# A change to a kernel

A Trainium2 kernel in raw Bass. Each change is traced through the code before it is run; then its result is given, and at the end why.

## The inputs

From the reference program:

~~~python
D_MODEL = 1024
BATCH = 1
SEQ = 512
DEPTH = 2
DEC_BATCH = 8
DEC_SEQ = 16
PAST_LEN = 256
CHUNK = 64
N_EVEN = (DEPTH + 1) // 2
N_ODD = DEPTH // 2
POOL_WINDOWS = (2, 4, 8, 16)
N_POOL_GROUPS = len(POOL_WINDOWS)
D_POOL = D_MODEL // 2
POOL_GROUP = D_POOL // N_POOL_GROUPS
POOL_HIST = max(POOL_WINDOWS) - 1
SG_CHUNK = 128
D_SG = D_MODEL // 2
SG_HEADS = 4
SG_HEAD = D_SG // SG_HEADS
D_IN_EVEN = D_POOL + 2 * D_SG
GLA_HEADS = 4
GLA_DK = D_MODEL // 2 // GLA_HEADS
GLA_DV = D_MODEL // GLA_HEADS
GLA_GATE_RANK = 16
GLA_TAU = 16.0
D_QK = GLA_HEADS * GLA_DK
D_V = GLA_HEADS * GLA_DV
D_IN_ODD = 2 * D_QK + 2 * D_V + GLA_GATE_RANK
D_FF = -(-8 * D_MODEL // (3 * 256)) * 256
EPS = 1e-6
kernel_name = "streaming_pool_sgmlp_gla_hybrid_step"
_drawn_inputs = setup_inputs
def setup_inputs(seed: int = 0) -> dict:
    key = jax.random.key(seed)
    ks = jax.random.split(key, 32)
    nrm = lambda k, shape, s: jax.random.normal(k, shape, jnp.float32) * s
    gain = lambda k, shape: 1.0 + 0.05 * jax.random.normal(k, shape, jnp.float32)
    return {
        'x_prompt': nrm(ks[0], (BATCH, SEQ, D_MODEL), 1.0),
        'x_sample': nrm(ks[1], (DEC_BATCH, DEC_SEQ, D_MODEL), 1.0),
        'state_pool': nrm(ks[2], (N_EVEN, DEC_BATCH, POOL_HIST, D_POOL), 1.0),
        'state_gla': nrm(ks[3], (N_ODD, DEC_BATCH, GLA_HEADS, GLA_DK, GLA_DV), 1.0),
        'pre_mix_g': gain(ks[4], (DEPTH, D_MODEL)),
        'post_mix_g': gain(ks[5], (DEPTH, D_MODEL)),
        'pre_ffn_g': gain(ks[6], (DEPTH, D_MODEL)),
        'post_ffn_g': gain(ks[7], (DEPTH, D_MODEL)),
        'w_in_even': nrm(ks[8], (N_EVEN, D_MODEL, D_IN_EVEN), D_MODEL ** -0.5),
        'w_pool': nrm(ks[9], (N_EVEN, N_POOL_GROUPS, POOL_GROUP, POOL_GROUP), POOL_GROUP ** -0.5),
        'pool_scale': 1.0 + 0.1 * jax.random.normal(ks[10], (N_EVEN, D_POOL), jnp.float32),
        'ln_v_g': gain(ks[11], (N_EVEN, D_SG)),
        'ln_v_b': nrm(ks[12], (N_EVEN, D_SG), 0.02),
        'w_s': nrm(ks[13], (N_EVEN, SG_HEADS, SG_CHUNK, SG_CHUNK), SG_CHUNK ** -0.5),
        'b_s': 1.0 + 0.1 * jax.random.normal(ks[14], (N_EVEN, SG_HEADS, SG_CHUNK), jnp.float32),
        'w_out_even': nrm(ks[15], (N_EVEN, D_POOL + D_SG, D_MODEL), (D_POOL + D_SG) ** -0.5),
        'w_in_odd': nrm(ks[16], (N_ODD, D_MODEL, D_IN_ODD), D_MODEL ** -0.5),
        'w_gate2': nrm(ks[17], (N_ODD, GLA_GATE_RANK, D_QK), GLA_GATE_RANK ** -0.5),
        'b_gate': 1.0 + 0.1 * jax.random.normal(ks[18], (N_ODD, D_QK), jnp.float32),
        'g_onorm': gain(ks[19], (N_ODD, D_V)),
        'w_out_odd': nrm(ks[20], (N_ODD, D_V, D_MODEL), D_V ** -0.5),
        'w_ffn_gate': nrm(ks[21], (DEPTH, D_MODEL, D_FF), D_MODEL ** -0.5),
        'w_ffn_up': nrm(ks[22], (DEPTH, D_MODEL, D_FF), D_MODEL ** -0.5),
        'w_ffn_down': nrm(ks[23], (DEPTH, D_FF, D_MODEL), D_FF ** -0.5),
    }
def setup_inputs(seed=0):
    import zlib
    import numpy as np
    out = dict(_drawn_inputs(seed))
    spreads = {}
    factors = {'ln_v_b': 2.879}
    for name, (base, spread) in spreads.items():
        noise = np.random.default_rng([zlib.crc32(name.encode()), seed]).standard_normal(out[name].shape)
        drawn = base * np.exp(spread * noise) if base else spread * noise
        out[name] = __import__('jax').numpy.asarray(drawn.astype(out[name].dtype))
    for name, factor in factors.items():
        out[name] = (out[name] * factor).astype(out[name].dtype)
    return out
~~~

## The kernel

This version passes the check below. Parts that the changes do not touch are left out, as marked.

~~~python
from contextlib import ExitStack
import concourse.bass as bass
import numpy as np
from concourse import mybir
F32 = mybir.dt.float32
F32R = mybir.dt.float32r
U32 = mybir.dt.uint32
ACT = mybir.ActivationFunctionType
ALU = mybir.AluOpType
P = 128
D = 1024
KB = D // P
PROMPT, STREAMS, STEP = 512, 8, 16
T = PROMPT + STREAMS * STEP
TT = T // P
HALF = T // 2
EPS = 1e-6
# ... lines 18 to 20 left out
HEADS, DK, DV = 4, 128, 256
# ... lines 22 to 25 left out
UW = 2 * P
CONSTS = 4 * P + 66
PRE_MIX, POST_MIX, PRE_FFN, POST_FFN, POOL_SCALE, O_NORM, ROWS = 0, 16, 32, 48, 64, 68, 76
U_AU, U_V, U_OUT0, U_FF0 = 0, 4, 6, 10
FF_UNITS = sum(2 * n + 4 for _, n in FF_PARTS)
U_QK = U_FF0 + FF_UNITS
# ... lines 32 to 35 left out
U_FF1 = U_OUT1 + 4
UNITS = U_FF1 + FF_UNITS
G_AU, G_OUT0, G_FF0 = 0, 4, 8
G_QK = G_FF0 + FF_UNITS
G_G = G_QK + 1
G_OUT1 = G_QK + 5
G_FF1 = G_OUT1 + 4
# ... lines 43 to 49 left out
def encoder(nc, a):
    with ExitStack() as ctx:
        base, end = nc.sbuf_base, nc.sbuf_usable_end
        base = (base + 63) // 64 * 64
        def at(name, offset, shape, dt=F32, parts=P):
# ... lines 55 to 70 left out
        xh = at("xh", o_xh, [KB, T], F32R)
        xl = at("xl", o_xl, [KB, T], F32R)
        y = at("y", o_y, [KB, T])
        hh = at("hh", o_hh, [KB, T], F32R)
        hl = at("hl", o_hl, [KB, T], F32R)
        stage = at("stage", o_stage, [2, KB * UW])
        wh = at("wh", o_wh, [2, KB, UW], F32R)
        wl = at("wl", o_wl, [2, KB, UW], F32R)
        rs = at("rs", o_rs, [T])
        sq = at("sq", o_sq, [2, T])
        acc = at("acc", o_acc, [2, T])
# ... lines 82 to 87 stand in the diff
        fix = cst[:, 4 * P:4 * P + 64].rearrange("p (g t) -> p g t", g=4)
        par = cst[:, 4 * P + 64:4 * P + 66]
        ones = at("ones", o_const + 2368, [P])
# ... lines 91 to 93 left out
        ss, ms, rstd = small[:, 0:20], small[:, 20:40], small[:, 40:60]
        minus_half = small[:, 60:80]
        rpre = small[:, 80:85]
# ... lines 97 to 139 left out
        ps = ctx.enter_context(nc.psum_tensor("ps", [P, 8, 512], F32))
        flat = ps[:].rearrange("p b n -> p (b n)")
        def sem(name):
            return ctx.enter_context(nc.semaphore(name))
        w_loaded = [sem("w_loaded0"), sem("w_loaded1")]
        w_hi, w_lo, w_used = sem("w_hi"), sem("w_lo"), sem("w_used")
        acc_empty = sem("acc_empty")
# ... lines 147 to 150 left out
        xh_done, xl_done = sem("xh_done"), sem("xl_done")
        squares, squares_added = sem("squares"), sem("squares_added")
        sums_full, ms_done, rstd_done = sem("sums_full"), sem("ms_done"), sem("rstd_done")
# ... lines 154 to 160 stand in the diff
        x0_sums = sem("x0_sums")
        a_last_done, windows_done, pooled_done, ya_full = sem("a_last_done"), sem("windows_done"), sem("pooled_done"), sem("ya_full")
        u_done, v_full, v_gelu, vms_done = sem("u_done"), sem("v_full"), sem("v_gelu"), sem("vms_done")
# ... lines 164 to 187 left out
        U_QKS = (U_QK, U_QK + 2, U_QK + 3, U_QK + 4)
        G_QKS = (G_QK, G_QK + 2, G_QK + 3, G_QK + 4)
        GATED_BANK = (0, 2, 4, 6, 0, 2, 0, 2)
# ... lines 191 to 202 stand in the diff
        def banks4(g):
            b = 4 * (g % 2)
            return ps[:, b:b + 4, 0:HALF].rearrange("p (m h) n -> p m h n", m=2)
        def span(b, n=T):
            return flat[:, 512 * b:512 * b + n]
        def halved(t):
            return t.rearrange("p (h n) -> p h n", h=2)
        def two(t, k):
            return t[:, bass.ds(k, 2), :].rearrange("p m (h n) -> p m h n", h=2)
        def rs_twice():
            return halved(rs[:]).unsqueeze(1).broadcast_to([P, 2, 2, HALF])
# ... lines 214 to 232 stand in the diff
            def load(u, src, wait=True):
                if wait:
                    sp.wait_ge(w_lo, u - 1)
                src = src.rearrange("(k p) c -> p k c", p=P)
                nk, width = src.shape[1:]
                dst = stage[:, u % 2, 0:nk * width].rearrange("p (k c) -> p k c", c=width)
                sp.dma_start(dst, src).then_inc(w_loaded[u % 2], 16)
            def load_loop(u0, pairs, src):
                with sp.Fori(0, pairs) as i:
                    for j in range(2):
                        u = u0 + j
                        sp.wait_ge(w_lo, i * 2 + (u - 1))
                        dst = stage[:, u % 2, :].rearrange("p (k c) -> p k c", c=UW)
                        s = src(i, j).rearrange("(k p) c -> p k c", p=P)
                        sp.dma_start(dst[:, 0:s.shape[1], :], s).then_inc(w_loaded[u % 2], 16)
# ... lines 248 to 255 left out
            for name in ("pre_mix_g", "post_mix_g", "pre_ffn_g", "post_ffn_g", "pool_scale", "g_onorm"):
                src = a[name].rearrange("l (k p) -> (l k) p", p=P)
# ... lines 258 to 260 left out
            for t in range(TT):
                src = a["x_prompt"][0, tile(t), :] if t < 4 else a["x_sample"].rearrange("b s d -> (b s) d")
# ... lines 263 to 280 left out
            for t in range(TT):
                dst = a["y_prompt"][0, tile(t), :] if t < 4 else a["y_sample"].rearrange("b s d -> (b s) d")
# ... lines 283 to 291 left out
        def _(pe):
# ... lines 293 to 307 left out
            def frames_unit(u, bank, half, wait=None, event=None):
                pe.wait_ge(w_lo, u + 1)
                for t in range(TT):
                    if wait is not None:
                        wait(t)
                    for k in range(KB):
                        for n, (w, mv_) in enumerate(((wh, xh), (wl, xh), (wh, xl))):
                            last = pe.matmul(ps[:, bank[t], half * UW:(half + 1) * UW], mv_[:, k, tile(t)], w[:, u % 2, k, :],
                                             start=(k == 0 and n == 0), stop=(k == KB - 1 and n == 2))
                    if t == TT - 1:
                        last.then_inc(w_used, 1)
                    elif event is not None:
                        last.then_inc(event, 1)
            def sum_tiles(bank, src, tiles, first=False):
                for t in tiles:
# ... lines 323 to 334 stand in the diff
                        last = pe.matmul(out[:, m, h, :], w[:, u % 2, k, m * P:(m + 1) * P], mv_[:, k, h * HALF:(h + 1) * HALF],
                                         start=(k == 0 and n == 0), stop=(k == nk - 1 and n == 2))
                return last
            def last_y_unit(u, B, mh, ml, nk):
# ... lines 339 to 390 stand in the diff
                    part(v, out, xh, xl, 1, 1, range(KB), KB).then_inc(w_used, 1)
            def gate_up(u, g, pairs, first):
                with pe.Fori(first, pairs) as i:
                    for j in range(2):
                        unit(u + j, g + j, xh, xl, di=i * 2)
# ... lines 396 to 398 left out
            def ffn(u, g, pair, B):
                for n, (f, pairs) in enumerate(FF_PARTS):
                    gate_up(u, g, pairs, int(n == 0))
                    u, g = u + 2 * pairs, g + 2 * pairs
                    ready = lambda k: hid_ready(pair, k)
# ... lines 404 to 412 left out
            def last_ffn(u, g, pair):
                for n, (f, pairs) in enumerate(FF_PARTS):
                    gate_up(u, g, pairs, int(n == 0))
                    u, g = u + 2 * pairs, g + 2 * pairs
                    nk = 2 * pairs
# ... lines 418 to 467 left out
            def first_unit(h):
                for n, (w, mv_) in enumerate(((wh, xh), (wh, xl), (wl, xh))):
                    if n == 2 and h == 0:
                        pe.wait_ge(w_lo, 1)
# ... lines 472 to 479 left out
            pe.wait_ge(w_hi, 1)
            pe.wait_ge(x0_lo, 3)
            first_unit(0)
            pe.wait_ge(x0_lo, TT)
# ... lines 484 to 490 stand in the diff
                    continue
                pe.wait_ge(w_lo, u + 1)
                if u == 3:
                    pe.wait_ge(acc_empty, u - 1)
                    pe.wait_ge(small_loads, 16 * SMALL_LOADS)
                    for h in range(4):
                        last = pe.transpose(ps[:, 7, h * P:h * P + STREAMS * HIST], hist[0:STREAMS * HIST, tile(h)], ident[0:STREAMS * HIST, 0:STREAMS * HIST])
# ... lines 498 to 500 left out
                if u == 1:
                    pe.wait_ge(rs_done, 1)
# ... lines 503 to 587 left out
            def streams(h):
# ... lines 589 to 597 left out
                for b in range(STREAMS):
                    q = slice(32 * (b // 2), 32 * (b // 2) + 32)
                    last = pe.matmul(out[q, :], qm[:, h, b % 2, q], Ss[:, h % 2, b, :], start=False, stop=(b == STREAMS - 1),
                                     skip_group_check=True)
# ... lines 602 to 680 left out
        def _(dve):
# ... lines 682 to 686 left out
            def lo(u, di=0):
                dve.wait_ge(w_hi, di + (u + 1))
                s = u % 2
                dve.tensor_tensor(wl[:, s].rearrange("p k c -> p (k c)"), stage[:, s, :],
                                  f32(wh[:, s].rearrange("p k c -> p (k c)")), ALU.subtract).then_inc(w_lo, 1)
# ... lines 692 to 770 stand in the diff
                    lo(u + 2, di=i * 2)
                    scaled(two(up, 0), u + 1, g + 1, di=i * 2)
                    dve.wait_ge(silu_done, i + (pair + 1))
                    dve.wait_ge(acc_empty, i * 2 + (g + 2))
                    dve.tensor_tensor(up[:], up[:], gate[:], ALU.mult).then_inc(hid_done, 1)
                    lo(u + 3, di=i * 2)
                    dve.wait_ge(hid_hi, i + (pair + 1))
                    dve.tensor_tensor(hl[:, bass.ds(i * 2, 2), :], up[:], f32(hh[:, bass.ds(i * 2, 2), :]), ALU.subtract).then_inc(hid_lo, 1)
# ... lines 779 to 793 left out
            def y_tile(n, t, cols, add, bank):
                dst = yF[:, t, cols]
                ins = dve.tensor_tensor(dst, dst, ps[:, bank, 0:UW], ALU.add) if add else dve.tensor_copy(dst, ps[:, bank, 0:UW])
                ins.then_inc(y_tile_out, 1)
            def last_ffn(u, g, pair):
# ... lines 799 to 822 left out
                for m in range(4):
                    for t in range(TT):
# ... lines 825 to 833 left out
                        if t == 0:
                            dve.wait_ge(y_tile_sq, 3 * TT)
                            step(dve.tensor_tensor(ss[:, 0:5], ss[:, 0:5], ss[:, 5:10], ALU.add))
                            step(dve.tensor_tensor(ss[:, 0:5], ss[:, 0:5], ss[:, 10:15], ALU.add))
                            step(dve.tensor_scalar(ss[:, 0:5], ss[:, 0:5], 1.0 / D, EPS, ALU.mult, ALU.add))
# ... lines 839 to 841 left out
                        dve.scalar_tensor_tensor(ms[:, t:t + 1], ss[:, 15 + t:16 + t], 1.0 / D, ss[:, t:t + 1], ALU.mult, ALU.add).then_inc(tile_ms, 1)
                    if m == 3:
# ... lines 844 to 851 stand in the diff
            dve.tensor_copy(gains[:], ps[:, 0, 0:ROWS]).then_inc(rows_done, 1)
            dve.wait_ge(rows_done, 1)
            def x0_low(t):
                dve.wait_ge(x0_hi, t + 1)
                dve.tensor_tensor(xl[:, :, tile(t)], xg[:, t % 2], f32(xh[:, :, tile(t)]), ALU.subtract).then_inc(x0_lo, 1)
            for t in range(TT):
# ... lines 858 to 860 left out
                dve.tensor_tensor(xg[:, t % 2], span(4 + 2 * (t % 2), D).rearrange("p (k n) -> p k n", n=P),
                                  gains[:, PRE_MIX:PRE_MIX + KB].unsqueeze(2).broadcast_to([P, KB, P]), ALU.mult).then_inc(xg_done, 1)
                if t:
                    x0_low(t - 1)
# ... lines 865 to 871 stand in the diff
            for u in range(4):
                if u < 2:
                    dve.wait_ge(w_used, u + 1)
                    src = banks4(u)
                    dst = winA[:, 2 * u:2 * u + 2, :]
                    n = PROMPT - HALF
                    dve.tensor_tensor(dst[:, :, 16:16 + HALF], src[:, :, 0, :], rs[:, 0:HALF].unsqueeze(1).broadcast_to([P, 2, HALF]), ALU.mult)
# ... lines 879 to 883 left out
                    last.then_inc(acc_empty, 1)
# ... lines 885 to 900 left out
            for gr, w in enumerate(WINDOWS):
                s = (winB, winC)[gr % 2][:, gr, :]
                own = winA[:, gr, :]
                dve.scalar_tensor_tensor(s[:, 16:16 + PROMPT], s[:, 16:16 + PROMPT], 1.0 / w, own[:, 16:16 + PROMPT], ALU.mult, ALU.subtract).then_inc(pooled_done, 1)
                s, own = (t_[:, 16 + PROMPT:].rearrange("p (b s) -> p b s", s=32)[:, :, 16:] for t_ in (s, own))
# ... lines 906 to 914 left out
            for t in range(TT):
# ... lines 916 to 920 left out
                dve.tensor_tensor(v[:, t, :], v[:, t, :], lng[:], ALU.mult).then_inc(v_gained, 1)
            for gr, b in enumerate((6, 4, 0, 2)):
                dve.wait_ge(xh_done, X_OUT0 + gr + 1)
                dve.scalar_tensor_tensor(xl[:, gr, :], span(b), gain(POOL_SCALE + gr), f32(xh[:, gr, :]), ALU.mult, ALU.subtract).then_inc(xl_done, 1)
            dve.wait_ge(u_done, 2)
            def yb_low(t):
                dve.wait_ge(yb_hi, t + 1)
                dve.tensor_tensor(xl[:, 4:8, tile(t)], uT[:, :, tile(t)], f32(xh[:, 4:8, tile(t)]), ALU.subtract).then_inc(yb_lo, 1)
            for t, b in enumerate((6, 7, 4, 5, 6)):
                dve.wait_ge(yb_full, t + 1)
                step(dve.tensor_tensor(ps[:, b, :], ps[:, b, :], bs[:, int(t == 4), :], ALU.add))
                dve.tensor_tensor(uT[:, :, tile(t)], ps[:, b, :].rearrange("p (h t) -> p h t", h=4), uT[:, :, tile(t)], ALU.mult).then_inc(yb_done, 1)
                if t:
                    yb_low(t - 1)
            yb_low(TT - 1)
# ... lines 936 to 944 stand in the diff
                    lo(u + 2)
                else:
                    dve.wait_ge(w_used, U_G + 1)
                    dve.tensor_tensor(halved(zf[:]), banks4(G_G)[:, 0], halved(rs[:]), ALU.mult).then_inc(acc_empty, 1)
                    lo(U_G + 2)
                if j == 1:
                    for t, b in enumerate((6, 7, 4, 5, 6)):
                        dve.wait_ge(gate_full, t + 1)
                        dve.tensor_tensor(la[:, t, :], ps[:, b, :], bg[:], ALU.add).then_inc(gx_done, 1)
                    dve.wait_ge(gx_done, TT)
                    step(dve.tensor_scalar(lmin[:], la[:], 0.0, None, ALU.min))
                    dve.scalar_tensor_tensor(la[:], lmin[:], -2.0, la[:], ALU.mult, ALU.add).then_inc(gabs_done, 1)
# ... lines 957 to 978 left out
            norms, squared = [0], [0]
# ... lines 980 to 984 left out
            def normed(t, heads):
# ... lines 986 to 989 left out
                cols = slice(c0, c0 + len(heads))
                dve.tensor_scalar(ms[:, cols], ss[:, cols], 1.0 / DV, EPS, ALU.mult, ALU.add).then_inc(o_ms, 1)
                dve.wait_ge(o_rstd, n)
                for h in heads:
                    src = span(3, D)[:, h * DV:(h + 1) * DV] if len(heads) > 1 else ps[:, SO_BANK[h % 2], 0:DV]
# ... lines 995 to 997 left out
            for what, *n in CORE:
# ... lines 999 to 1028 left out
                else:
                    p, t = n
                    for tt in {3: (), 4: (3, 4)}.get(t, (t,)) if p else ():
                        dve.wait_ge(r_done, TT + tt + 1)
                        dve.wait_ge(o_normed, len(_NORMS) if tt > 1 else O_NORMED[tt])
                        dve.tensor_tensor(rg[:, tt, :].rearrange("p (k n) -> p k n", n=P), rg[:, tt, :].rearrange("p (k n) -> p k n", n=P),
                                          qk[:, :, tile(tt)], ALU.mult).then_inc(gated, 1)
                    if t == 3:
                        lo(U_R + 2 * p + 2)
                    elif t == 4 and p == 0:
                        lo(U_R + 3)
            for k in range(KB):
                dve.wait_ge(xh_done, X_OUT1 + k + 1)
# ... lines 1042 to 1048 stand in the diff
        @block.scalar
        def _(act):
            def hi(u, di=0):
                s = u % 2
                n = di * 8 if not isinstance(di, int) else 0
                act.wait_ge(w_loaded[s], n + 16 * (u // 2 + 1))
# ... lines 1055 to 1089 stand in the diff
                    act.wait_ge(acc_empty, i * 2 + (g + 1))
                    act.activation(gate[:], gate[:], ACT.Silu).then_inc(silu_done, 1)
                    hi(u + 3, di=i * 2)
                    act.wait_ge(hid_done, i + (pair + 1))
                    act.activation(hh[:, bass.ds(i * 2, 2), :], up[:], ACT.Copy).then_inc(hid_hi, 1)
            def ffn(u, g, pair, B):
                for n, (f, pairs) in enumerate(FF_PARTS):
# ... lines 1097 to 1160 left out
            for t in range(TT):
                if t < 4:
                    act.wait_ge(v_full, t + 1)
                else:
                    act.wait_ge(w_used, U_V + 2)
                if t >= 2:
                    act.wait_ge(v_normed, t - 1)
                act.activation(gv[:, t % 2, :], ps[:, t, :], ACT.Gelu_apprx_tanh, scale=rpre[:, t:t + 1]).then_inc(v_gelu, 1)
            hi(U_OUT0 + 1)
            for gr, b in enumerate((6, 4, 0, 2)):
                act.wait_ge(ya_full, gr + 1)
                act.activation(xh[:, gr, :], span(b), ACT.Copy, scale=gain(POOL_SCALE + gr)).then_inc(xh_done, 1)
            for t in range(TT):
                act.wait_ge(yb_done, t + 1)
                act.activation(xh[:, 4:8, tile(t)], uT[:, :, tile(t)], ACT.Copy).then_inc(yb_hi, 1)
            act.wait_ge(v_done, TT)
# ... lines 1177 to 1185 stand in the diff
            act.activation(la[:], la[:], ACT.Exp, scale=-1.0).then_inc(act_step, 1)
            act.wait_ge(act_step, 1)
            act.activation(la[:], la[:], ACT.Ln, bias=1.0).then_inc(gln_done, 1)
            hi(U_QK + 5)
            hi(U_QK + 6)
            for h, b in enumerate((4, 6, 0, 2)):
                act.wait_ge(cum_full, h + 1)
                act.activation(cum[:, h, :], span(b), ACT.Copy, scale=1.0 / TAU).then_inc(cum_done, 1)
# ... lines 1194 to 1226 left out
            for what, *n in CORE:
# ... lines 1228 to 1251 left out
                for h in heads:
                    src = ps[:, SO_BANK[h % 2], 0:DV] if what == "streams" else span(3, D)[:, h * DV:(h + 1) * DV]
# ... lines 1254 to 1256 left out
                    act.activation(rs[:, 0:DV], src, ACT.Square, accum_out=ss[:, 4 * t + h:4 * t + h + 1]).then_inc(o_squared, 1)
            for k in range(KB):
                act.wait_ge(gated_full, k + 1)
# ... lines 1260 to 1266 stand in the diff
            steps = [0]
            def step(ins):
# ... lines 1269 to 1286 stand in the diff
            pool.dma_start(cst[:, P:], a["consts"][:, P:]).then_inc(small_loads, 16)
            w_s = a["w_s"][0].rearrange("h t s -> t h s")
# ... lines 1289 to 1293 left out
            pool.dma_start(bs[:, 0, :], a["b_s"][0].rearrange("h t -> (h t)").partition_broadcast(P)).then_inc(small_loads, 16)
            pool.dma_start(wpool[:], a["w_pool"][0].rearrange("g c d -> c g d")).then_inc(small_loads, 16)
# ... lines 1296 to 1302 stand in the diff
                w, s0 = 1 << n, (2 << n) - 1
                step(pool.tensor_tensor(dst[:, n:4, s0:], src[:, n:4, s0:], src[:, n:4, s0 - w:AW - w], ALU.add))
            for gr in range(4):
                s = (winB, winC)[gr % 2][:, gr, 16:32]
                last = pool.tensor_tensor(s, s, fix[:, gr, :], ALU.mult)
            last.then_inc(windows_done, 1)
            for t in range(TT):
                pool.wait_ge(vms_done, t + 1)
                pool.tensor_tensor(vrstd[:, t:t + 1], vms[:, t % 2:t % 2 + 1], minus_half[:, 0:1], ALU.pow).then_inc(vrstd_done, 1)
                if t:
                    pool.wait_ge(v_gained, t)
                    pool.tensor_tensor(v[:, t - 1, :], v[:, t - 1, :], lnb[:], ALU.add).then_inc(v_done, 1)
            pool.wait_ge(v_gained, TT)
            pool.tensor_tensor(v[:, TT - 1, :], v[:, TT - 1, :], lnb[:], ALU.add).then_inc(v_done, 1)
# ... lines 1317 to 1364 left out
            for m in range(3):
                for t in range(TT):
                    pool.wait_ge(y_tile_sq, 5 * m + t + 1)
                    cols = slice(m * UW, (m + 1) * UW)
# ... lines 1369 to 1396 left out
    for name, shape in _OUTS.items():
# ... lines 1398 to 1401 left out
~~~

## The check

Each version is built for the chip and then run in the instruction-level simulator with its race detector on. The run must end, and the outputs must be finite and agree with the reference within bounds. A version can fail by a data race, a semaphore race, a deadlock, NaN or inf, wrong values, a read of memory that it has not written, or a refusal by the build. The simulator fills memory that was never written with NaN and refuses most reads of bytes that still belong to an earlier tile.

## Change 1, to the kernel above

~~~diff
--- before.py
+++ after.py
@@ -82,6 +82,9 @@
         gate = at("gate", o_gate, [2, T])
         up = at("up", o_up, [2, T])
         diag = at("diag", o_diag, [TT, P])
+        HG = 64
+        GROUPS = HALF // HG
+        diag64 = diag[:].rearrange("p t n -> p (t n)")[0:HG, 0:HALF].rearrange("p (t n) -> p t n", n=HG)
         cst = at("cst", o_const, [CONSTS])
         ident = cst[:, 0:P]
         tri = cst[:, P:4 * P].rearrange("p (m t) -> p m t", m=3)
@@ -154,7 +157,7 @@
         diag_done, r_full, rs_done = sem("diag_done"), sem("r_full"), sem("rs_done")
         y_blocks_full, y_stands, y_scaled = sem("y_blocks_full"), sem("y_stands"), sem("y_scaled")
         x_added_dve, x_added_pool = sem("x_added_dve"), sem("x_added_pool")
-        x_squares, x_squares_added = sem("x_squares"), sem("x_squares_added")
+        x_squares, x_squares_first, x_squares_added = sem("x_squares"), sem("x_squares_first"), sem("x_squares_added")
         rows_full, rows_done, x0_full, x0_done = sem("rows_full"), sem("rows_done"), sem("x0_full"), sem("x0_done")
         xg_done, x0_hi, x0_lo = sem("xg_done"), sem("x0_hi"), sem("x0_lo")
         ws_full, ws_done, hist_full, hist_done = sem("ws_full"), sem("ws_done"), sem("hist_full"), sem("hist_done")
@@ -191,12 +194,16 @@
         KT_BANK = (4, 6, 2, 0)
         SO_BANK = (7, 3)
         KV_RING = (1, 2, 5, 6)
-        NORM = {"pre0": 0, "post0": 1, "preF0": 2, "postF0": 3, "pre1": 4, "post1": 5, "preF1": 6}
-        X_OUT0, X_FF0, X_IN1, X_OUT1, X_FF1 = 0, 4, 12, 20, 28
+        PRE0 = 0
+        def post_norm(n, h):
+            return 3 * n + 1 + h
+        def pre_norm(n):
+            return 3 * n + 3
+        X_OUT0, X_FF0, X_IN1, X_OUT1, X_FF1 = 0, 4, 20, 36, 44
         BOUNDS = (
-            dict(n=0, post="post0", pre="preF0", gp=POST_MIX, gq=PRE_FFN, g=G_FF0, x=X_FF0),
-            dict(n=1, post="postF0", pre="pre1", gp=POST_FFN, gq=PRE_MIX + 8, g=G_QK, x=X_IN1),
-            dict(n=2, post="post1", pre="preF1", gp=POST_MIX + 8, gq=PRE_FFN + 8, g=G_FF1, x=X_FF1),
+            dict(n=0, gp=POST_MIX, gq=PRE_FFN, g=G_FF0, x=X_FF0),
+            dict(n=1, gp=POST_FFN, gq=PRE_MIX + 8, g=G_QK, x=X_IN1),
+            dict(n=2, gp=POST_MIX + 8, gq=PRE_FFN + 8, g=G_FF1, x=X_FF1),
         )
         def f32(t):
             return t.bitcast(F32)
@@ -214,19 +221,24 @@
         def tile(t):
             return slice(t * P, (t + 1) * P)
         def norm_banks(g):
-            b = 4 * ((g + 1) % 2)
-            return b, b + 2, b + 3
+            own, other = 4 * (g % 2), 4 * ((g + 1) % 2)
+            return (own + 1, other + 2), (own + 3, other + 3), other + 2, other + 3
         def tile_bank(odd, t):
             return (4 * (G_FF1 % 2) + (5 + t % 3 if odd else t)) % 8
-        ADDED_BY_DVE = (0, 4)
-        def wait_x_added(engine, n, k):
-            if k in ADDED_BY_DVE:
-                engine.wait_ge(x_added_dve, len(ADDED_BY_DVE) * n + ADDED_BY_DVE.index(k) + 1)
-            else:
-                done = sum(j not in ADDED_BY_DVE for j in range(k + 1))
-                engine.wait_ge(x_added_pool, (KB - len(ADDED_BY_DVE)) * n + done)
         def gain(row):
             return gains[:, row:row + 1]
+        def half(t, i):
+            h, k = divmod(i, KB)
+            return t[:, k, h * HALF:(h + 1) * HALF]
+        PIECES = 2 * KB
+        LAG = 3
+        ADDED_BY_DVE = (0, 6)
+        def wait_x_added(engine, n, i):
+            if i in ADDED_BY_DVE:
+                engine.wait_ge(x_added_dve, len(ADDED_BY_DVE) * n + ADDED_BY_DVE.index(i) + 1)
+            else:
+                done = sum(j not in ADDED_BY_DVE for j in range(i + 1))
+                engine.wait_ge(x_added_pool, (PIECES - len(ADDED_BY_DVE)) * n + done)
         block = ctx.enter_context(nc.Block())
         @block.sync
         def _(sp):
@@ -323,12 +335,26 @@
                     last = pe.matmul(ps[:, bank, t:t + 1], src[:, tile(t)], ones[:, 0:1], start=(first and t == 0), stop=True,
                                      skip_group_check=True)
                 return last
-            def spread(name, b):
-                pe.wait_ge(diag_done, NORM[name] + 1)
+            def spread(n, b):
+                pe.wait_ge(diag_done, n + 1)
                 for h in range(2):
                     last = pe.matmul(ps[:, b + h, 0:HALF], ones[:], diag[:].rearrange("p t n -> p (t n)")[:, h * HALF:(h + 1) * HALF],
                                      start=True, stop=True)
                 last.then_inc(r_full, 1)
+            def sum_half(B, h):
+                bank = norm_banks(B["g"])[1][h]
+                pe.wait_ge(squares_added, 5 * B["n"] + 4 + h)
+                pe.wait_ge(squares, 7 * B["n"] + 5 + 2 * h)
+                for n, src in enumerate((acc[:, 0], sq[:, 1])):
+                    for t in range(GROUPS):
+                        c = h * HALF + t * HG
+                        last = pe.matmul(ps[0:HG, bank, t:t + 1], src[:, c:c + HG], ones[:, 0:1], start=(n == 0 and t == 0), stop=True,
+                                         skip_group_check=True)
+                last.then_inc(sums_full, 1)
+            def spread_half(B, h):
+                pe.wait_ge(diag_done, post_norm(B["n"], h) + 1)
+                pe.matmul(ps[:, norm_banks(B["g"])[0][h], 0:HALF], ones[0:HG, :], diag64.rearrange("p t n -> p (t n)"),
+                          start=True, stop=True).then_inc(r_full, 1)
             def part(u, out, mh, ml, m, h, ks, nk):
                 for k in ks:
                     for n, (w, mv_) in enumerate(((wh, mh), (wh, ml), (wl, mh))):
@@ -339,52 +365,54 @@
                 g, out = B["g"] - 1, banks4(B["g"] - 1)
                 pe.wait_ge(w_lo, u + 1)
                 pe.wait_ge(acc_empty, g - 1)
-                for h in range(2):
-                    last = part(u, out, mh, ml, 0, h, range(nk), nk)
-                last.then_inc(y_blocks_full, 1)
-                part(u, out, mh, ml, 1, 0, range(nk), nk).then_inc(y_blocks_full, 1)
-                part(u, out, mh, ml, 1, 1, range(nk), nk).then_inc(w_used, 1)
+                for m, h in ((0, 0), (1, 0), (0, 1)):
+                    part(u, out, mh, ml, m, h, range(nk), nk).then_inc(y_blocks_full, 1)
+                pe.wait_ge(acc_empty, g)
+                sum_half(B, 0)
+                now = min(nk, 6)
+                last = part(u, out, mh, ml, 1, 1, range(now), nk)
+                if now == nk:
+                    last.then_inc(w_used, 1)
+                spread_half(B, 0)
+                if now < nk:
+                    part(u, out, mh, ml, 1, 1, range(now, nk), nk).then_inc(w_used, 1)
             def boundary(B, u, blocks=2):
-                behind, ahead, bank = norm_banks(B["g"])
-                sq_n, g = 6 * B["n"], B["g"]
-                pe.wait_ge(acc_empty, g)
-                pe.wait_ge(squares_added, 4 * (B["n"] + 1))
-                sum_tiles(bank, acc[:, 0], range(TT), first=True)
-                pe.wait_ge(squares, sq_n + 5)
-                sum_tiles(bank, sq[:, 1], range(2))
-                pe.wait_ge(squares, sq_n + 6)
-                sum_tiles(bank, sq[:, 1], range(2, TT)).then_inc(sums_full, 1)
-                spread(B["post"], behind)
+                _, _, ahead, bank = norm_banks(B["g"])
+                g = B["g"]
                 out = banks4(g)
                 pe.wait_ge(w_lo, u + 1)
-                for k in range(KB):
+                for i in range(PIECES):
+                    h, k = divmod(i, KB)
                     for n, (w, mv_, ready) in enumerate(((wh, xh, xh_done), (wl, xh, None), (wh, xl, xl_done))):
                         if ready is not None:
-                            pe.wait_ge(ready, B["x"] + k + 1)
+                            pe.wait_ge(ready, B["x"] + i + 1)
                         for m in range(2):
-                            for h in range(2):
-                                last = pe.matmul(out[:, m, h, :], w[:, u % 2, k, m * P:(m + 1) * P], mv_[:, k, h * HALF:(h + 1) * HALF],
-                                                 start=(k == 0 and n == 0), stop=(k == KB - 1 and n == 2))
+                            last = pe.matmul(out[:, m, h, :], w[:, u % 2, k, m * P:(m + 1) * P], half(mv_, i),
+                                             start=(k == 0 and n == 0), stop=(k == KB - 1 and n == 2))
+                    if i == 1:
+                        pe.wait_ge(acc_empty, g)
+                        sum_half(B, 1)
+                    elif i == 7:
+                        spread_half(B, 1)
                 last.then_inc(w_used, 1)
-                out = banks4(g + 1)
-                pe.wait_ge(w_lo, u + 2)
-                pe.wait_ge(y_scaled, KB * (B["n"] + 1))
-                v = u + 1
-                def first(ks):
-                    for k in ks:
-                        for n, (w, mv_) in enumerate(((wh, xh), (wh, xl), (wl, xh))):
+                out, v = banks4(g + 1), u + 1
+                pe.wait_ge(w_hi, u + 2)
+                def first(passes):
+                    for n, (w, mv_) in passes:
+                        for k in range(KB):
                             wt = w[:, v % 2, k, 0:P] if blocks == 2 else w[:, v % 2, k // 2, (k % 2) * P:(k % 2 + 1) * P]
                             for h in range(2):
                                 last = pe.matmul(out[:, 0, h, :], wt, mv_[:, k, h * HALF:(h + 1) * HALF],
                                                  start=(k == 0 and n == 0), stop=(k == KB - 1 and n == 2))
                     return last
-                first(range(5))
-                pe.wait_ge(x_squares_added, 4 * (B["n"] + 1))
+                first(((0, (wh, xh)), (1, (wh, xl))))
+                pe.wait_ge(x_squares_added, 3 * (B["n"] + 1))
                 sum_tiles(bank, acc[:, 0], range(TT), first=True).then_inc(sums_full, 1)
-                last = first(range(5, KB))
+                pe.wait_ge(w_lo, u + 2)
+                last = first(((2, (wl, xh)),))
                 if blocks == 1:
                     last.then_inc(w_used, 1)
-                spread(B["pre"], ahead)
+                spread(pre_norm(B["n"]), ahead)
                 pe.wait_ge(rs_done, 2 + B["n"])
                 if blocks == 2:
                     part(v, out, xh, xl, 1, 0, range(KB), KB)
@@ -484,7 +512,7 @@
             first_unit(1).then_inc(w_used, 1)
             pe.wait_ge(x0_done, TT)
             pe.wait_ge(consts_set, 2)
-            spread("pre0", 6)
+            spread(PRE0, 6)
             for u in range(1, 4):
                 if u == 2:
                     unit(u, u, xh, xl)
@@ -692,79 +720,96 @@
             def scaled(dst, u, g, di=0):
                 dve.wait_ge(w_used, di + (u + 1))
                 dve.tensor_tensor(dst, banks4(g), rs_twice(), ALU.mult).then_inc(acc_empty, 1)
-            def norm(name, bank, width=D):
-                n = NORM[name]
-                if bank is not None:
+            def norm(n, src, dst, eyes, out):
+                norm_ms(n, src, dst[0])
+                norm_diag(n, dst[1], eyes, out)
+            def norm_ms(n, src, dst):
+                if n == PRE0:
+                    dve.wait_ge(x0_sums, TT)
+                else:
                     dve.wait_ge(sums_full, n)
-                    src = ps[:, bank, 0:TT]
-                else:
-                    dve.wait_ge(x0_sums, TT)
-                    src = ss[:, 0:TT]
-                dve.tensor_scalar(ms[:, 0:TT], src, 1.0 / width, EPS, ALU.mult, ALU.add).then_inc(ms_done, 1)
+                dve.tensor_scalar(dst, src, 1.0 / D, EPS, ALU.mult, ALU.add).then_inc(ms_done, 1)
+            def norm_diag(n, r, eyes, out):
                 dve.wait_ge(rstd_done, n + 1)
-                dve.tensor_tensor(diag[:], ident.unsqueeze(1).broadcast_to([P, TT, P]),
-                                  rstd_of(name).unsqueeze(2).broadcast_to([P, TT, P]), ALU.mult).then_inc(diag_done, 1)
-            def x_lo(k, row, n):
-                dve.wait_ge(xh_done, n + 1)
-                dve.scalar_tensor_tensor(xl[:, k, :], x[:, k, :], gain(row + k), f32(xh[:, k, :]), ALU.mult, ALU.subtract).then_inc(xl_done, 1)
+                shape = list(out.shape)
+                dve.tensor_tensor(out, eyes.unsqueeze(1).broadcast_to(shape), r.unsqueeze(2).broadcast_to(shape), ALU.mult).then_inc(diag_done, 1)
+            def norm_ahead(n, src):
+                norm(n, src, (ms[:, 0:TT], rpre), ident, diag[:])
+            def half_ms(B, h):
+                cols = slice(h * GROUPS, (h + 1) * GROUPS)
+                norm_ms(post_norm(B["n"], h), ps[0:HG, norm_banks(B["g"])[1][h], 0:GROUPS], ms[0:HG, cols])
+            def half_diag(B, h):
+                cols = slice(h * GROUPS, (h + 1) * GROUPS)
+                norm_diag(post_norm(B["n"], h), rstd[0:HG, cols], ident[0:HG, 0:HG], diag64)
+            def x_lo(B, i):
+                dve.wait_ge(xh_done, B["x"] + i + 1)
+                dve.scalar_tensor_tensor(half(xl, i), half(x, i), gain(B["gq"] + i % KB), f32(half(xh, i)), ALU.mult, ALU.subtract).then_inc(xl_done, 1)
             def y_out(u, g, m, add, di=0):
                 dve.wait_ge(w_used, di + (u + 1))
                 if add:
                     dve.tensor_tensor(two(y, m), two(y, m), banks4(g), ALU.add).then_inc(acc_empty, 1)
                 else:
                     dve.tensor_copy(two(y, m), banks4(g)).then_inc(acc_empty, 1)
+            def last_piece(B, add, m, h):
+                dst, src = y[:, 6 + m, h * HALF:(h + 1) * HALF], banks4(B["g"] - 1)[:, m, h, :]
+                return dve.tensor_tensor(dst, dst, src, ALU.add) if add else dve.tensor_copy(dst, src)
             def y_units(u, B, add):
-                g = B["g"] - 4
+                g, n = B["g"] - 4, B["n"]
                 for m in range(3):
                     y_out(u + m, g + m, 2 * m, add)
                     lo(u + m + 2)
                     if m:
-                        dve.wait_ge(squares, 6 * B["n"] + m + 1)
+                        dve.wait_ge(squares, 7 * n + m + 1)
                         if m == 2:
-                            dve.wait_ge(squares_added, 4 * B["n"] + 1)
+                            dve.wait_ge(squares_added, 5 * n + 1)
                         dve.tensor_tensor(acc[:], acc[:], sq[:], ALU.add).then_inc(squares_added, 1)
-                dve.wait_ge(squares_added, 4 * B["n"] + 2)
+                dve.wait_ge(squares_added, 5 * n + 2)
                 dve.tensor_tensor(acc[:, 0], acc[:, 0], acc[:, 1], ALU.add).then_inc(squares_added, 1)
-                def piece(m, h):
-                    dst, src = y[:, 6 + m, h], banks4(g + 3)[:, m, :, :] if h.stop - h.start > HALF else banks4(g + 3)[:, m, h.start // HALF, :]
-                    if h.stop - h.start > HALF:
-                        dst = halved(dst)
-                    return dve.tensor_tensor(dst, dst, src, ALU.add) if add else dve.tensor_copy(dst, src)
-                dve.wait_ge(y_blocks_full, 2 * B["n"] + 1)
-                piece(0, slice(0, T)).then_inc(y_stands, 1)
-                dve.wait_ge(y_blocks_full, 2 * B["n"] + 2)
-                piece(1, slice(0, HALF)).then_inc(y_stands, 1)
-                dve.wait_ge(squares, 6 * B["n"] + 4)
-                dve.wait_ge(squares_added, 4 * B["n"] + 3)
-                dve.tensor_tensor(acc[:, 0], acc[:, 0], sq[:, 0], ALU.add).then_inc(squares_added, 1)
-                dve.wait_ge(w_used, u + 4)
-                piece(1, slice(HALF, T)).then_inc(acc_empty, 1)
-            def boundary(B, u):
-                behind, ahead, bank = norm_banks(B["g"])
-                norm(B["post"], bank)
-                lo(u + 1)
-                dve.wait_ge(r_full, NORM[B["post"]] + 1)
-                r = ps[:, behind:behind + 2, 0:HALF]
-                for k in range(KB):
-                    dve.scalar_tensor_tensor(halved(y[:, k, :]), halved(y[:, k, :]), gain(B["gp"] + k), r, ALU.mult, ALU.mult).then_inc(y_scaled, 1)
-                    if k in ADDED_BY_DVE:
-                        dve.wait_ge(y_scaled, KB * B["n"] + k + 1)
-                        dve.tensor_tensor(x[:, k, :], x[:, k, :], y[:, k, :], ALU.add).then_inc(x_added_dve, 1)
-                    if k:
-                        x_lo(k - 1, B["gq"], B["x"] + k - 1)
-                x_lo(KB - 1, B["gq"], B["x"] + KB - 1)
-                for j in range(4):
-                    if j < 3:
-                        dve.wait_ge(x_squares, KB * B["n"] + 2 * j + 4)
-                    if j:
-                        dve.wait_ge(x_squares_added, 4 * B["n"] + j)
-                    first, second, out = ((y[:, 0:2], y[:, 2:4], acc[:]), (acc[:], y[:, 4:6], acc[:]), (acc[:], y[:, 6:8], acc[:]),
-                                          (acc[:, 0], acc[:, 1], acc[:, 0]))[j]
-                    dve.tensor_tensor(out, first, second, ALU.add).then_inc(x_squares_added, 1)
-                norm(B["pre"], bank)
-                if B["n"] == 1:
+                for i, (m, h) in enumerate(((0, 0), (1, 0), (0, 1))):
+                    dve.wait_ge(y_blocks_full, 3 * n + i + 1)
+                    last_piece(B, add, m, h).then_inc(y_stands, 1)
+                    if i:
+                        cols = slice((i - 1) * HALF, i * HALF)
+                        dve.wait_ge(squares, 7 * n + (4, 6)[i - 1])
+                        dve.wait_ge(squares_added, 5 * n + 2 + i)
+                        dve.tensor_tensor(acc[:, 0, cols], acc[:, 0, cols], sq[:, 0, cols], ALU.add).then_inc(squares_added, 1)
+                half_ms(B, 0)
+                half_diag(B, 0)
+            def boundary(B, u, add):
+                n = B["n"]
+                for i in range(PIECES):
+                    h, k = divmod(i, KB)
+                    if k == 0:
+                        dve.wait_ge(r_full, post_norm(n, h) + 1)
+                    dve.scalar_tensor_tensor(half(y, i), half(y, i), gain(B["gp"] + k), ps[:, norm_banks(B["g"])[0][h], 0:HALF],
+                                             ALU.mult, ALU.mult).then_inc(y_scaled, 1)
+                    if i in ADDED_BY_DVE:
+                        dve.wait_ge(y_scaled, PIECES * n + i + 1)
+                        dve.tensor_tensor(half(x, i), half(x, i), half(y, i), ALU.add).then_inc(x_added_dve, 1)
+                    if i == 0:
+                        dve.wait_ge(w_used, u)
+                        last_piece(B, add, 1, 1).then_inc(acc_empty, 1)
+                    if i >= LAG:
+                        x_lo(B, i - LAG)
+                    if i == 4:
+                        half_ms(B, 1)
+                    elif i == 6:
+                        lo(u + 1)
+                        half_diag(B, 1)
+                for i in range(PIECES - LAG, PIECES):
+                    x_lo(B, i)
+                dve.wait_ge(x_squares_first, n + 1)
+                dve.wait_ge(x_squares, PIECES * n + 14)
+                dve.tensor_tensor(acc[:], acc[:], y[:, 4:6], ALU.add).then_inc(x_squares_added, 1)
+                dve.wait_ge(x_squares, PIECES * n + 16)
+                dve.wait_ge(x_squares_added, 3 * n + 1)
+                dve.tensor_tensor(acc[:], acc[:], y[:, 6:8], ALU.add).then_inc(x_squares_added, 1)
+                dve.wait_ge(x_squares_added, 3 * n + 2)
+                dve.tensor_tensor(acc[:, 0], acc[:, 0], acc[:, 1], ALU.add).then_inc(x_squares_added, 1)
+                norm_ahead(pre_norm(n), ps[:, norm_banks(B["g"])[3], 0:TT])
+                if n == 1:
                     lo(u + 2)
-                dve.wait_ge(rs_done, 2 + B["n"])
+                dve.wait_ge(rs_done, 2 + n)
             def gate_up(u, g, pair, pairs):
                 with dve.Fori(0, pairs) as i:
                     scaled(two(gate, 0), u, g, di=i * 2)
@@ -844,8 +889,6 @@
                         final(TT - 1)
                     if u + m + 2 < UNITS:
                         lo(u + m + 2)
-            def rstd_of(name):
-                return (rpre if name.startswith("pre") else rstd[:, 0:TT])
             dve.memset(ones[:], 1.0).then_inc(consts_set, 1)
             dve.memset(minus_half, -0.5).then_inc(consts_set, 1)
             dve.wait_ge(rows_full, 1)
@@ -865,7 +908,7 @@
                 if t == 3:
                     lo(0)
             x0_low(TT - 1)
-            norm("pre0", None)
+            norm_ahead(PRE0, ss[:, 0:TT])
             lo(1)
             dve.wait_ge(rs_done, 1)
             stream_r = rs[:, PROMPT:].rearrange("p (b s) -> p b s", s=STEP)
@@ -936,9 +979,9 @@
             lo(U_OUT0 + 1)
             dve.wait_ge(mixer_stores, 16 * MIXER_STORES)
             y_units(U_OUT0, BOUNDS[0], False)
-            boundary(BOUNDS[0], U_FF0)
+            boundary(BOUNDS[0], U_FF0, False)
             ffn(U_FF0, G_FF0, 0, BOUNDS[1])
-            boundary(BOUNDS[1], U_QK)
+            boundary(BOUNDS[1], U_QK, True)
             for j, u in enumerate(U_QKS):
                 scaled(two(qk, 2 * j), u, G_QKS[j])
                 if j:
@@ -1042,7 +1085,7 @@
                 dve.scalar_tensor_tensor(xl[:, k, :], span(GATED_BANK[k]), gain(O_NORM + k), f32(xh[:, k, :]), ALU.mult, ALU.subtract).then_inc(xl_done, 1)
             lo(U_OUT1 + 1)
             y_units(U_OUT1, BOUNDS[2], False)
-            boundary(BOUNDS[2], U_FF1)
+            boundary(BOUNDS[2], U_FF1, False)
             dve.wait_ge(prompt_out, 16)
             dve.wait_ge(gain_load, 16)
             last_ffn(U_FF1, G_FF1, sum(n for _, n in FF_PARTS))
@@ -1055,35 +1098,41 @@
                 if u >= 2:
                     act.wait_ge(w_used, di + (u - 1))
                 act.activation(wh[:, s].rearrange("p k c -> p (k c)"), stage[:, s, :], ACT.Copy).then_inc(w_hi, 1)
-            def x_hi(k, row):
-                act.activation(xh[:, k, :], x[:, k, :], ACT.Copy, scale=gain(row + k)).then_inc(xh_done, 1)
             def y_units(u, B):
                 n, g = B["n"], B["g"] - 4
                 for m in range(3):
                     hi(u + m + 2)
                     act.wait_ge(acc_empty, g + m + 1)
                     if m == 2:
-                        act.wait_ge(squares_added, 4 * n + 1)
+                        act.wait_ge(squares_added, 5 * n + 1)
                     act.activation((acc, sq, sq)[m][:], y[:, 2 * m:2 * m + 2, :], ACT.Square).then_inc(squares, 1)
-                act.wait_ge(y_stands, 2 * n + 1)
-                act.wait_ge(squares_added, 4 * n + 2)
-                act.activation(sq[:, 0], y[:, 6, :], ACT.Square).then_inc(squares, 1)
-                act.wait_ge(y_stands, 2 * n + 2)
-                act.activation(sq[:, 1, 0:HALF], y[:, 7, 0:HALF], ACT.Square).then_inc(squares, 1)
-                act.wait_ge(acc_empty, g + 4)
-                act.activation(sq[:, 1, HALF:], y[:, 7, HALF:], ACT.Square).then_inc(squares, 1)
-                hi(u + 5)
+                act.wait_ge(squares_added, 5 * n + 2)
+                for i, (m, h) in enumerate(((0, 0), (1, 0), (0, 1))):
+                    act.wait_ge(y_stands, 3 * n + i + 1)
+                    square_piece(m, h)
+            def square_piece(m, h):
+                cols = slice(h * HALF, (h + 1) * HALF)
+                act.activation(sq[:, m, cols], y[:, 6 + m, cols], ACT.Square).then_inc(squares, 1)
             def rs_copy(n, b):
                 act.wait_ge(r_full, n + 1)
                 act.activation(halved(rs[:]), ps[:, b:b + 2, 0:HALF], ACT.Copy).then_inc(rs_done, 1)
-            def boundary(B):
-                for k in range(KB):
-                    wait_x_added(act, B["n"], k)
-                    x_hi(k, B["gq"])
-                    act.activation(y[:, k, :], x[:, k, :], ACT.Square).then_inc(x_squares, 1)
-                if B["n"] == 1:
-                    hi(U_QK + 2)
-                rs_copy(NORM[B["pre"]], norm_banks(B["g"])[1])
+            def boundary(B, u):
+                n, squared = B["n"], 0
+                for i in range(PIECES):
+                    wait_x_added(act, n, i)
+                    act.activation(half(xh, i), half(x, i), ACT.Copy, scale=gain(B["gq"] + i % KB)).then_inc(xh_done, 1)
+                    if i == 0:
+                        act.wait_ge(acc_empty, B["g"])
+                        square_piece(1, 1)
+                    elif i == 3:
+                        hi(u + 1)
+                    target = i - 3 if i < 12 else 2 * i - 15 if i < PIECES - 1 else PIECES
+                    while squared < target:
+                        act.activation(half(y, squared), half(x, squared), ACT.Square).then_inc(x_squares, 1)
+                        squared += 1
+                if n == 1:
+                    hi(u + 2)
+                rs_copy(pre_norm(n), norm_banks(B["g"])[2])
             def gate_up(u, g, pair, pairs):
                 with act.Fori(0, pairs) as i:
                     hi(u + 2, di=i * 2)
@@ -1177,9 +1226,9 @@
             act.dma_start(a["sg_v_sample"][0].rearrange("b s d -> (b s) d"), v[:, 4, :]).then_inc(mixer_stores, 16)
             act.wait_ge(mixer_stores, 16 * MIXER_STORES)
             y_units(U_OUT0, BOUNDS[0])
-            boundary(BOUNDS[0])
+            boundary(BOUNDS[0], U_FF0)
             ffn(U_FF0, G_FF0, 0, BOUNDS[1])
-            boundary(BOUNDS[1])
+            boundary(BOUNDS[1], U_QK)
             hi(U_QK + 3)
             hi(U_QK + 4)
             act.wait_ge(gabs_done, 1)
@@ -1260,7 +1309,7 @@
                 act.activation(xh[:, k, :], span(GATED_BANK[k]), ACT.Copy, scale=gain(O_NORM + k)).then_inc(xh_done, 1)
             hi(U_OUT1 + 1)
             y_units(U_OUT1, BOUNDS[2])
-            boundary(BOUNDS[2])
+            boundary(BOUNDS[2], U_FF1)
             last_ffn(U_FF1, G_FF1, sum(n for _, n in FF_PARTS))
         @block.gpsimd
         def _(pool):
@@ -1269,18 +1318,26 @@
                 steps[0] += 1
                 ins.then_inc(pool_step, 1)
                 pool.wait_ge(pool_step, steps[0])
-            def norm(name):
-                n = NORM[name]
+            def norm(n, dst, src):
                 pool.wait_ge(ms_done, n + 1)
-                dst = rpre if name.startswith("pre") else rstd[:, 0:TT]
-                pool.tensor_tensor(dst, ms[:, 0:TT], minus_half[:, 0:TT], ALU.pow).then_inc(rstd_done, 1)
+                pool.tensor_tensor(dst, src, minus_half[0:src.shape[0], 0:src.shape[1]], ALU.pow).then_inc(rstd_done, 1)
+            def norm_ahead(n):
+                norm(n, rpre, ms[:, 0:TT])
+            def norm_half(B, h):
+                cols = slice(h * GROUPS, (h + 1) * GROUPS)
+                norm(post_norm(B["n"], h), rstd[0:HG, cols], ms[0:HG, cols])
             def boundary(B):
-                norm(B["post"])
-                for k in range(KB):
-                    if k not in ADDED_BY_DVE:
-                        pool.wait_ge(y_scaled, KB * B["n"] + k + 1)
-                        pool.tensor_tensor(x[:, k, :], x[:, k, :], y[:, k, :], ALU.add).then_inc(x_added_pool, 1)
-                norm(B["pre"])
+                n = B["n"]
+                norm_half(B, 0)
+                for i in range(PIECES):
+                    if i not in ADDED_BY_DVE:
+                        pool.wait_ge(y_scaled, PIECES * n + i + 1)
+                        pool.tensor_tensor(half(x, i), half(x, i), half(y, i), ALU.add).then_inc(x_added_pool, 1)
+                    if i == 4:
+                        norm_half(B, 1)
+                pool.wait_ge(x_squares, PIECES * n + 12)
+                pool.tensor_tensor(acc[:], y[:, 0:2], y[:, 2:4], ALU.add).then_inc(x_squares_first, 1)
+                norm_ahead(pre_norm(n))
             pool.memset(wsn[:, 1], 0.0).then_inc(zeroed, 1)
             pool.memset(winA[:, :, 0:16], 0.0).then_inc(zeroed, 1)
             pool.memset(winA[:, :, 16 + PROMPT:].rearrange("p g (b s) -> p g b s", s=32)[:, :, :, 0:1], 0.0).then_inc(zeroed, 1)
@@ -1296,7 +1353,7 @@
             pool.dma_start(lng[:], a["ln_v_g"][0].partition_broadcast(P)).then_inc(small_loads, 16)
             pool.dma_start(lnb[:], a["ln_v_b"][0].partition_broadcast(P)).then_inc(small_loads, 16)
             pool.wait_ge(consts_set, 2)
-            norm("pre0")
+            norm_ahead(PRE0)
             pool.wait_ge(acc_empty, 2)
             pool.wait_ge(hist_done, 1)
             for n, (src, dst) in enumerate(((winA, winB), (winB, winC), (winC, winB), (winB, winC))):
~~~

### Trace

1. Hunks in order.
   - `diag64`: view of `diag`, partitions 0:64, 320 columns as [5, 64]. HG = 64, GROUPS = 5.
   - New semaphore `x_squares_first`.
   - `NORM` becomes `PRE0`, `post_norm` = 3n+1+h, `pre_norm` = 3n+3. The X bases become 0, 4, 20, 36, 44.
   - `norm_banks` returns pairs. `half`, PIECES = 16, LAG = 3, `ADDED_BY_DVE` = (0, 6).
   - PE: `sum_half`, `spread_half`, a reordered `last_y_unit`, and a `boundary` over 16 pieces.
   - DVE: `norm_ms`/`norm_diag`, `last_piece`, `y_units`, `boundary` with delayed `x_lo`. `rstd_of` is removed.
   - ACT: squares by piece, `hi(u + 1)` moved into `boundary`.
   - Pool: `norm_half`, 14 adds per boundary, a first `acc` add.
   - Call sites gain arguments.

2. Half statistics. For h, group t has columns h·320+64t onward. `sum_half` writes `ps[0:HG, bank, t:t+1]`, so partition p holds column 64t+p. The first matmul has start, which on this chip clears the bank's bits on quadrants 0 and 1 only (the Trainium skill, PSUM page). The `acc` pass then overwrites columns 0 to 4 and the `sq` pass adds. `norm_diag` gives ident[p,n]·r[p,t], and `ones[0:HG, :]` against it yields r for column 64t+n on all 128 partitions. Contraction 64, output 320 fp32, within one bank. The values are right.

3. Can the half banks collide with the units? With own = 4(g%2), half 0 uses own+3 for sums and own+1 for spread. `pe.wait_ge(acc_empty, g)`, local g = B.g−1, says unit B.g−2 has left the own banks. The boundary writes own+0 and own+2 for i = 0..7, and own+1/own+3 only from i = 8, behind `xh_done` x+9. That needs `y_scaled` 16n+9, so DVE has ended its half 0 reads. Half 1 sums go to other+3 after `acc_empty` B.g. No bank is shared in time.

4. Squares at n = 0. ACT: three pair squares give 1..3, then pieces (0,0), (1,0), (0,1) give 4, 5, 6, and (1,1) gives 7 in `boundary`. DVE `squares_added`: 1, 2, 3, then 4 for the low half behind squares 4, and 5 for the high half behind squares 6. `sum_half(B, 0)` waits for 4 and 5; `sum_half(B, 1)` for 5 and 7. Each count covers the bytes read.

5. `last_y_unit`, n = 0, nk = 8. PE issues (0,0), (1,0), (0,1), raising `y_blocks_full` to 3, then sums half 0 (`sums_full` 1), runs six k of (1,1), and waits `diag_done` 2 for `spread_half(B, 0)`. Could DVE need `w_used` first? Its wait on `w_used` u comes in `boundary` after `r_full` 2, and `half_diag(B, 0)` closes `y_units`. Pool supplies `rstd_done` 2 from `ms_done` 2. The spread raises `r_full` to 2 and the rest of (1,1) raises `w_used`. This closes.

6. DVE boundary by hand, n = 0, x = 4, `xl_done` at 4 after the four pooled blocks.
   - i = 0: `r_full` ≥ 2 holds; scale, add, last piece (`acc_empty` reaches B.g).
   - i = 1, 2: scale.
   - i = 3: scale, then `x_lo(B, 0)`, `xl_done` 5.
   - i = 4: scale, `x_lo(B, 1)`, `xl_done` 6, then `half_ms(B, 1)` waits `sums_full` 2.

   Does PE reach that sum? It stands after piece 1, needing `xh_done` 6 and `xl_done` 6, both available. `sum_half(B, 1)` then finds `acc_empty` and squares 7. It closes, with `x_lo(B, 1)` ahead of the wait as the closing line.

7. Continue DVE: i = 5 does `x_lo(B, 2)` (7), i = 6 `x_lo(B, 3)` (8), then `lo(u + 1)` and `half_diag(B, 1)`. ACT has issued `hi(u + 1)` after piece 3, and Pool `norm_half(B, 1)` after its i = 4 add, so both waits are met and `diag_done` becomes 3. i = 7 does `x_lo(B, 4)`, `xl_done` 9. At i = 8, k = 0, DVE meets `dve.wait_ge(r_full, post_norm(n, h) + 1)`, that is `r_full` ≥ 3, before scaling and before `x_lo(B, 5)`.

8. Who raises `r_full` to 3? Only `spread_half(B, 1)`, which PE issues under `elif i == 7`, after the matmuls of piece 7. Those stand behind `pe.wait_ge(ready, B["x"] + i + 1)` for `xl_done`. Piece 4 needs 9, which holds. Piece 5 needs 10, piece 7 needs 12. The value stops at 9, since the tenth increment is `x_lo(B, 5)`, issued at DVE's i = 8 behind the `r_full` wait. PE waits at piece 5 for DVE, and DVE at piece 8 for PE.

9. Can another increment break the cycle? In the printed code `r_full` rises only in `spread` and `spread_half`: PRE0 gave 1, half 0 gave 2, and the next `spread` comes later in PE's stream. `xl_done` had exactly X_FF0 = 4 beforehand, from `for gr, b in enumerate((6, 4, 0, 2))`. A wait stands in the queue's instruction stream; the Trainium skill (TensorE page) describes only LDWEIGHTS being pulled ahead, MATMULs staying in program order, so the spread cannot overtake piece 5. The cycle stands on every schedule.

10. Remaining places. Pool's first sum at `x_squares` 12 covers indices 0..3 and 8..11, exactly y[:,0:4]. DVE's 14 and 16 cover the rest. ACT's targets run 8 at i = 11, 9, 11, 13, then 16, never past i. `diag` reuse is ordered by `r_full`. `minus_half[0:64, 0:5]` matches its operands. The pre-norm sums and spread use other+3 and other+2/other+3 after their readers. No race shows there.

11. Weighing: the counts, banks and half statistics agree with each other. The one fault is the place of `spread_half(B, 1)` against LAG = 3: it needs eight low pieces while DVE can deliver five before needing it. It is met at the first boundary, before any output is stored from there. The forecast is a deadlock.

Verdict before the run: it deadlocks (chance of passing: 3 in 100).

### Result

The version deadlocked.

~~~text
DeadlockException: Deadlock detected!
simulate(): machine quiescent with 76 timeline(s) still parked — deadlock:
  core 0 I-10111: parked on SemWait { wait: SyncWait { sync_type: semaphore, id: 103, ant_name: Some("w_lo"), wait_mode: sem_ge_reg, wait_value: None, wait_reg: Some("SP_tmp_149") }, receive_overhead_ns: 0 }
  core 0 I-1740: parked on SemWait { wait: SyncWait { sync_type: semaphore, id: 120, ant_name: Some("xl_done"), wait_mode: sem_ge_imm, wait_value: Some(10), wait_reg: None }, receive_overhead_ns: 29 }
~~~

## Trying a fix

Step 8 found it: the PE wait on `xl_done` for 10 is `B["x"] + i + 1` at piece 5. The `w_lo` wait is SP's, a separate timeline. The repair tried here issues `spread_half(B, 1)` after piece 4, the last piece served before DVE's `r_full` wait; LAG stays.

~~~diff
--- before.py
+++ after.py
@@ -393,5 +393,5 @@
                         pe.wait_ge(acc_empty, g)
                         sum_half(B, 1)
-                    elif i == 7:
+                    elif i == 4:
                         spread_half(B, 1)
                 last.then_inc(w_used, 1)
~~~

Piece 4 needs `xl_done` 9, supplied by `x_lo(B, 4)` at DVE's i = 7, after `half_diag(B, 1)`. The spread then raises `r_full` to 3 before DVE needs it at i = 8. The same counts hold at all three boundaries. Its bank, other+2, is already free behind `acc_empty` at i = 1, so the earlier place adds no collision. The remaining risk is a fault in the later boundary or left-out lines that the deadlock hid. Chance of passing: 88 in 100.

The patched version passed the check.

The run confirms that the spread behind piece 4 closes the wait at every boundary and that no second fault hid there; the patched version was not run on a chip. The patch cures the fault and keeps the halves and `LAG = 3`. It gives up the matmuls of pieces 5 to 7 ahead of the spread. Another place, by reading only, is DVE: `x_lo` for pieces 5 to 7 before its `r_full` wait.

## Why change 1 failed

The deciding rule comes from the code: each engine's stream stops at its wait, and the increments lie behind the other's wait. Before the change, PE's `boundary` issued `spread(B["post"], behind)` ahead of its first `xl_done` wait, so the spread needed no low piece. A chip would hang too; the Trainium skill's page on debugging hangs names an unsatisfiable set of semaphore waits as a cause.

The trace in hindsight. The forecast was right, and by the real cause. Steps 7 and 8 decided it, and both hold.

Step 9 rested its list of `r_full` increments on the printed lines, with parts of the kernel left out; the parked wait for 10 fits the start value of 4 it used. Step 10's bank, square and `diag` orders were closed by reading. The patched version keeps those lines, and its passing agrees with them in the simulator. The trace named no second fault, and the run showed none.

To carry over. When a pipeline is split into halves with a delayed producer, count the pieces the producer has issued before its wait for the next half's result, and compare that with the pieces the consumer must take before it issues that result.
